# Transformer layer with mixed attention, gated convolutional feed-forward and gated per-layer embeddings

A Trainium2 kernel in Tile, and a series of changes to it. Each change is traced through the code, then its result is given.

The kernel runs one layer over 512 tokens of width 2048: attention, `w_out`, a gated convolutional feed-forward block and a gated embedding projection. Each fp32 operand of a weight matmul is split into a float32r high part by ACT and a low part by DVE, and three matmuls per product accumulate in PSUM; the gate, up and last gate matrices use a seven-product block scheme (`Product`, `Half`). Weight chunks pass through three `raw` slots and four `wh` and `wl` slots, driven by `advance_dma` and `advance_split`. Activations share 69 `pages` slots of one tag, and PSUM is divided into four "g" and four "m" banks. Generators in `bg` advance one step per `tick()` between matmul groups, evacuations wait one group in `later`, and the tracked reads and writes of each tile order the engines.

## The inputs

The reference program's inputs, by name, type and shape:

~~~text
x: float32 [1, 512, 2048]
p: float32 [1, 1, 512, 256]
attn_norm: float32 [1, 2048]
w_in: float32 [1, 2048, 6662]
fox_bf: float32 [1, 6]
lb_logits: float32 [1, 512]
hgrn_onorm: float32 [1, 128]
fox_qnorm: float32 [1, 128]
fox_knorm: float32 [1, 128]
moba_qnorm: float32 [1, 128]
moba_knorm: float32 [1, 128]
w_out: float32 [1, 2048, 2048]
ffn_norm: float32 [1, 2048]
w_gate: float32 [1, 2048, 5632]
w_up: float32 [1, 2048, 5632]
conv_w: float32 [1, 3, 5632]
conv_b: float32 [1, 5632]
w_down: float32 [1, 5632, 2048]
ple_norm: float32 [1, 2048]
w_ple_gate: float32 [1, 2048, 2048]
w_ple_proj: float32 [1, 256, 2048]
~~~

## The kernel

This version passes the check below. Parts that the changes do not touch are left out, as marked.

~~~python
import math
from contextlib import ExitStack
import concourse.bass as bass
import concourse.tile as tile
from concourse import mybir
from concourse._compat import with_exitstack
from concourse.masks import make_identity
F32 = mybir.dt.float32
F32R = mybir.dt.float32r
I32 = mybir.dt.int32
AF = mybir.ActivationFunctionType
ALU = mybir.AluOpType
AX = mybir.AxisListType
P = 128
T = 512
NT = T // P
D = 2048
KT = D // P
NB = 512
A_H, B_H, C_H = 4, 6, 6
D_FF = 5632
NJ = D_FF // NB
PLE = 256
EPS = 1e-6
TINY = 1e-30
NEG = -1e30
QSCALE = 128 ** -0.5
AQ, AFC, AI, AG = 0, 512, 1024, 1536
BQ, BK, BV, BF_ = 2048, 2816, 3584, 4352
CQ, CK, CV = 4358, 5126, 5894
CHUNK = 1056
class Group:
    def __init__(self, form, w, rows, cols, act, kts, evac, need=None, kpg=4, kpc=2, kgs=None, banks="gggg"):
        self.form, self.w, self.rows, self.cols, self.act = form, w, rows, cols, act
        self.n = sum(n for _, n in cols)
# ... lines 36 to 48 left out
):
    nc = tc.nc
    PE, ACT, DVE, POOL, SP = nc.tensor, nc.scalar, nc.vector, nc.gpsimd, nc.sync
# ... lines 52 to 54 left out
    wpool = ctx.enter_context(tc.tile_pool(name="wpool", bufs=4))
    pages = ctx.enter_context(tc.tile_pool(name="pages", bufs=69))
    cpool = ctx.enter_context(tc.tile_pool(name="cpool", bufs=1))
    spool = ctx.enter_context(tc.tile_pool(name="spool", bufs=40))
    dpool = ctx.enter_context(tc.tile_pool(name="dpool", bufs=1, space=bass.MemoryType.DRAM))
    gpsum = ctx.enter_context(tc.tile_pool(name="gpsum", bufs=4, space=bass.MemoryType.PSUM))
    mpsum = ctx.enter_context(tc.tile_pool(name="mpsum", bufs=4, space=bass.MemoryType.PSUM))
    bctx = ExitStack()
    bpool = bctx.enter_context(tc.tile_pool(name="bpool", bufs=1))
    ctx.enter_context(tc.manual_schedule())
    xp_ = {}
    def open_xpool():
        bctx.close()
        xp_["p"] = ctx.enter_context(tc.tile_pool(name="xpool", bufs=2, reuse_waits="tile"))
    def xtile(tag):
        return xp_["p"].tile([P, 1024], F32, tag=tag, name=name(tag))
    uid = [0]
    def name(s):
        uid[0] += 1
        return f"{s}_{uid[0]}"
    def page(s="pg", dt=F32):
        return pages.tile([P, NB], dt, tag="pg", name=name(s))
    def small(s="sm"):
        return spool.tile([P, 16], F32, tag="sm", name=name(s))
    def const(shape, s, dt=F32):
        return cpool.tile(shape, dt, tag=s, name=s)
    def mbank():
        return mpsum.tile([P, NB], F32, tag="m", name=name("m"))
# ... lines 83 to 89 left out
    def rsqrt(y, a, n):
        t = small("nt")
        POOL.tensor_tensor(y[:, :n], a[:, :n], neghalf[:, :n], op=ALU.pow)
        POOL.tensor_tensor(t[:, :n], y[:, :n], y[:, :n], op=ALU.mult)
        POOL.tensor_tensor(t[:, :n], t[:, :n], a[:, :n], op=ALU.mult)
        POOL.tensor_scalar(t[:, :n], t[:, :n], -0.5, 1.5, op0=ALU.mult, op1=ALU.add)
        POOL.tensor_tensor(y[:, :n], y[:, :n], t[:, :n], op=ALU.mult)
    groups = []
    bg = []
    later = []
    def tick():
        for g in list(bg):
            try:
                next(g)
            except StopIteration:
                bg.remove(g)
    def after(gen):
        def g():
            yield
            yield from gen
        bg.append(g())
    def drain(*gens):
        for g in gens:
            while g in bg:
                try:
                    next(g)
                except StopIteration:
                    bg.remove(g)
    chunks = []
    wstate = {"dma": 0, "split": 0, "pre": 0, "raws": 0}
    def raw_tile():
        wstate["raws"] += 1
        return wpool.tile([P, CHUNK], F32, tag="raw", name=name("raw"), bufs=3)
    def split_into(c, src, m):
        h = wpool.tile([P, CHUNK], F32R, tag="wh", name=name("wh"), bufs=4)
        l = wpool.tile([P, CHUNK], F32R, tag="wl", name=name("wl"), bufs=4)
        c.h_, c.l_ = h[:, :m], l[:, :m]
        ACT.copy(c.h_, src)
        DVE.tensor_tensor(c.l_, src, c.h_.bitcast(F32), op=ALU.subtract)
    class Chunk:
        raw_need = 1
        look = 3
        early = False
        def clear(self):
            return True
        def __init__(self, g, kts):
            self.g, self.kts, self.nk = g, kts, len(kts)
# ... lines 137 to 148 left out
        def pre(self):
            pass
        def split(self):
            m = self.nk * self.g.n
            split_into(self, self.raw[:, :m], m)
            self.raw = None
            wstate["raws"] -= 1
    class Pair:
        def __init__(self, w, ct, done):
            self.w, self.ct, self.done = w, ct, done
        def block(self, t, r, c):
            n0 = (self.ct + c) * P
            v = self.w.rearrange("(m r p) n -> r p m n", r=2, p=P)[r]
            SP.dma_start(t[:, :1024].rearrange("p (m n) -> p m n", m=8), v[:, :, n0 : n0 + P])
    OPERAND = dict(P1="A11", P2="A12", P3="S4", P4="A22", P5="S1", P6="S2", P7="S3")
    class Product:
        look = 4
        early = True
        def clear(self):
            return True
        def __init__(self, pair, kind):
            self.pair, self.kind = pair, kind
            self.raw_need = 1 if kind in ("P1", "P5", "P2") else 0
# ... lines 172 to 201 left out
        def split(self):
            p_ = self.pair
            src = dict(
                P1=lambda: p_.b11, P2=lambda: p_.b21, P3=lambda: p_.b22, P4=lambda: p_.t2, P5=lambda: p_.t1,
                P6=lambda: p_.t2, P7=lambda: p_.t3,
            )[self.kind]()
            split_into(self, src[:, :1024], 1024)
    class Half:
        look = 4
        def __init__(self, c, kind, h, after):
            self.c, self.kind, self.h, self.after = c, kind, h, after
            self.raw_need = 1 if kind in ("P5", "P2") else 0
            self.early = (c.c, kind, h) != (0, "P5", 1)
            self.ready = False
        def clear(self):
            return self.after is None or self.after.ready
        def block(self, t, r, s):
            n0 = self.c.c * NB + s * 256
            v = self.c.w.rearrange("(m r p) n -> r p m n", r=2, p=P)[r][:, 4 * self.h : 4 * self.h + 4, n0 : n0 + 256]
            SP.dma_start(t[:, :1024].rearrange("p (m n) -> p m n", m=4), v)
# ... lines 222 to 246 left out
        def split(self):
            g, h = self.c, self.h
            src = dict(P2=g.b21, P7=g.b12, P3=g.b22).get(self.kind, g.b1)[h]
            split_into(self, src[:, :1024], 1024)
            self.ready = True
            if self.kind == "P7":
                wstate["raws"] -= 1
    class Columns:
        def __init__(self, w, c):
            self.w, self.c = w, c
            self.b1, self.b12, self.b21, self.b22 = ([None] * 2 for _ in range(4))
            self.s = {}
            self.res = {}
    def advance_dma(upto, must=False):
        while wstate["dma"] < min(upto, len(chunks)):
            c = chunks[wstate["dma"]]
            if wstate["raws"] + c.raw_need > 3 or not c.clear():
                assert not must
                return
            c.dma()
            wstate["dma"] += 1
    def advance_split(upto):
        while wstate["split"] < min(upto, len(chunks)):
            n = wstate["split"]
            advance_dma(n + 1, True)
            ahead = n + 2 if n + 1 < len(chunks) and chunks[n + 1].early else n + 1
            advance_dma(ahead, True)
            while wstate["pre"] < min(ahead, len(chunks)):
                chunks[wstate["pre"]].pre()
                wstate["pre"] += 1
            chunks[n].split()
            wstate["split"] += 1
            advance_dma(n + 1 + chunks[n].look)
    def run_group(g, i, kts, cs, nxt):
# ... lines 281 to 287 left out
        for b in range(nb):
            if b < len(nxt):
                advance_split(nxt[b].i + 1)
            if i == 0:
                g.ps[b] = gpsum.tile([P, NB], F32, tag="g", name=name("g")) if g.banks[b] == "g" else mbank()
# ... lines 293 to 295 left out
            for c in cs:
                vh = c.h_.rearrange("p (k n) -> p k n", k=c.nk)
                vl = c.l_.rearrange("p (k n) -> p k n", k=c.nk)
                for k, kt in enumerate(c.kts):
                    ah, al = g.act(kt)
                    st = i == 0 and kt == kts[0]
                    sp = last and kt == kts[-1]
                    if g.form == 1:
                        wh, wl = vh[:, k, b * P : b * P + P], vl[:, k, b * P : b * P + P]
                        PE.matmul(ps, wh, ah, start=st, stop=False)
                        PE.matmul(ps, wh, al, start=False, stop=False)
                        PE.matmul(ps, wl, ah, start=False, stop=sp)
                    else:
                        o = ps[:, :n]
                        th, tl = ah[:, t * P : t * P + P], al[:, t * P : t * P + P]
                        ch, cl = vh[:, k, cc * NB : cc * NB + n], vl[:, k, cc * NB : cc * NB + n]
                        PE.matmul(o, th, ch, start=st, stop=False)
                        PE.matmul(o, th, cl, start=False, stop=False)
                        PE.matmul(o, tl, ch, start=False, stop=sp)
            while later:
                later.pop(0)()
            if last:
                later.append(lambda g=g, b=b, ps=ps: g.evac(b, ps))
            tick()
        if last:
            g.ps = None
    def run_product(c, ks):
        p_, kind = c.pair, c.kind
        if c.need:
            c.need(ks)
        advance_split(products[0, "P1"].i + 4 if ks[-1] < 7 else c.i + 3)
        m = T // 2
        if ks[0] > 0:
            pass
        elif kind == "P1":
            p_.x = gpsum.tile([P, NB], F32, tag="g", name=name("x"))
        elif kind == "P2":
            p_.y = mbank()
        elif kind == "P5":
            p_.z = mbank()
        ps = dict(P1="x", P6="x", P7="x", P4="x", P2="y", P5="z", P3="z")[kind]
        ps = getattr(p_, ps)[:, :m]
        st = kind in ("P1", "P2", "P5")
        vh = c.h_.rearrange("p (k n) -> p k n", k=8)
        vl = c.l_.rearrange("p (k n) -> p k n", k=8)
        for k in ks:
            ah, al = sop[OPERAND[kind], k]
            PE.matmul(ps, vh[:, k, :], ah, start=st and k == 0, stop=False, skip_group_check=not st)
            PE.matmul(ps, vh[:, k, :], al, start=False, stop=False, skip_group_check=not st)
            PE.matmul(ps, vl[:, k, :], ah, start=False, stop=k == 7, skip_group_check=not st)
            if k == 3:
                tick()
        while later:
            later.pop(0)()
        if ks[-1] == 7:
            later.append(lambda: evac_product(p_, kind))
        tick()
    def evac_product(p_, kind):
# ... lines 354 to 364 left out
        elif kind == "P7":
            ACT.copy(p_.s1, x)
            DVE.tensor_tensor(p_.u[1][:, m:], p_.z[:, :m], p_.s1, op=ALU.add)
        elif kind == "P4":
            ACT.copy(p_.u[0][:, m:], x)
        elif kind == "P3":
            DVE.tensor_tensor(p_.u[1][:, :m], p_.z[:, :m], p_.s2, op=ALU.add)
            p_.done(p_)
    def run_half(c):
        g, kind, h = c.c, c.kind, c.h
        if c.need:
            c.need(h)
        advance_split(c.i + 3)
        if kind == "P7" and h == 0 and g.c == 0:
            while later:
                later.pop(0)()
        if h == 0 and kind == "P1":
            g.x = gpsum.tile([P, NB], F32, tag="g", name=name("x"))
        elif h == 0 and kind == "P2":
            g.y = mbank()
        elif h == 0 and kind == "P5":
            g.z = mbank()
        ps = getattr(g, dict(P1="x", P6="x", P7="x", P4="x", P2="y", P5="z", P3="z")[kind])
        st = kind in ("P1", "P2", "P5")
        vh = c.h_.rearrange("p (k n) -> p k n", k=4)
        vl = c.l_.rearrange("p (k n) -> p k n", k=4)
        for k in range(4):
            ah, al = eop[OPERAND[kind], 4 * h + k]
            for t in range(2):
                o, a = ps[:, t * 256 : t * 256 + 256], slice(t * P, t * P + P)
                f = st and h == 0 and k == 0 and t == 0
                skip = t == 1 or not st
                PE.matmul(o, ah[:, a], vh[:, k, :], start=f, stop=False, skip_group_check=skip)
                PE.matmul(o, ah[:, a], vl[:, k, :], start=False, stop=False, skip_group_check=skip)
                PE.matmul(o, al[:, a], vh[:, k, :], start=False, stop=h == 1 and k == 3, skip_group_check=skip)
            if k == 1:
                tick()
        while later:
            later.pop(0)()
        if h == 1:
            later.append(lambda: evac_half(g, kind))
        tick()
    def evac_half(g, kind):
        if kind in ("P1", "P6", "P7"):
            g.s[kind] = page("ps")
            ACT.copy(g.s[kind], g.x)
        if kind in ("P2", "P7", "P3"):
            q, a, th, s = dict(P2=(g.__dict__.get("y"), "P1", 0, 0), P7=(g.z, "P7", 1, 1), P3=(g.z, "P6", 0, 1))[kind]
            u = page("pu")
            if kind == "P3" and g.c == 3:
                for i in range(2):
                    v = slice(i * 256, i * 256 + 256)
                    DVE.tensor_tensor(u[:, v], q[:, v], g.s[a][:, v], op=ALU.add)
                    for _ in finish_ple(g, u, th, s, u, [i]):
                        pass
                return
            DVE.tensor_tensor(u, q, g.s[a], op=ALU.add)
            after(finish_ple(g, u, th, s, u, [0, 1]))
        elif kind == "P4":
            bg.append(finish_ple(g, page("pu"), 1, 0, g.x, [0, 1]))
    eop = {}
    sop = {}
    products = {}
    def run_groups(on_start=None):
        flat = []
        for g in groups:
            if isinstance(g, Half):
                flat.append((g, 0, None, [g]))
                continue
            if isinstance(g, tuple):
                c, ks = g
                if ks[0] == 0:
                    c.i = len(chunks)
                    chunks.append(c)
                flat.append((c, 0, ks, [c]))
                continue
            for i, kts in enumerate(g.kgs):
                cs = []
                for a in range(0, len(kts), g.kpc):
                    c = Chunk(g, kts[a : a + g.kpc])
                    c.i = len(chunks)
                    chunks.append(c)
                    cs.append(c)
                flat.append((g, i, kts, cs))
        splice(flat)
        chunks[:] = []
        for g, i, kts, cs in flat:
            for c in cs:
                if c not in chunks[-8:]:
                    c.i = len(chunks)
                    chunks.append(c)
        on_start()
        for n, (g, i, kts, cs) in enumerate(flat):
            nxt = flat[n + 1][3] if n + 1 < len(flat) else []
            if isinstance(g, Product):
                run_product(g, kts)
            elif isinstance(g, Half):
                run_half(g)
            else:
                run_group(g, i, kts, cs, nxt)
        while later:
            later.pop(0)()
        while bg:
            tick()
    def rows_to_columns(parts, t):
        n = sum(r for _, r in parts)
# ... lines 471 to 483 left out
    def rows(ap, r):
        return ap.rearrange("o (r c) -> (o r) c", c=P) if r > 1 else ap
    xp = [[None] * 4 for _ in range(4)]
    xk = [None] * 4
    def load_xk(kt):
        xk[kt] = page("x").rearrange("p (t c) -> p t c", t=4)
        SP.dma_start(xk[kt], x[:, kt * P : kt * P + P].rearrange("(t p) c -> p t c", p=P))
    def load_x(c):
        for t in range(NT):
            xp[t][c] = page("x")
            SP.dma_start(xp[t][c], x[t * P : t * P + P, c * NB : c * NB + NB])
# ... lines 495 to 520 left out
    class Act:
        def __init__(self, gain):
            self.gain = gain
            self.h, self.l = [None] * KT, [None] * KT
# ... lines 525 to 529 left out
            self.stats = 0
        def get(self, kt):
            return self.h[kt], self.l[kt]
        def turn(self, kt, src):
            c, o = kt // 4, (kt % 4) * P
            ps = mbank()
            for t in range(NT):
                s = src[t][c][:, o : o + P] if c or src is not xp else xk[kt][:, t, :]
                PE.transpose(ps[:, t * P : t * P + P], s, ident)
            self.h[kt], self.l[kt] = page("ah", F32R), page("al", F32R)
            gk = self.gain[:, kt : kt + 1]
            ACT.activation(self.h[kt], ps, AF.Copy, scale=gk)
            DVE.scalar_tensor_tensor(
                self.l[kt], ps, gk, self.h[kt].bitcast(F32), op0=ALU.mult, op1=ALU.subtract
            )
            self.done += 1
        def stat(self, t, c, src):
            junk = page("junk")
            ACT.activation(junk, src[t][c], AF.Square, accum_out=self.ss[:, t, 3 + c : 4 + c])
        def finish(self):
            a = small("a")
            DVE.tensor_reduce(a[:, :4], self.ss, axis=AX.X, op=ALU.add)
            POOL.tensor_scalar(a[:, :4], a[:, :4], 1.0 / D, EPS, op0=ALU.mult, op1=ALU.add)
            rsqrt(self.rstd, a, 4)
            self.stats = 1
        def broadcast(self):
            dg = page("dg")
            for t in range(NT):
                DVE.tensor_scalar(dg[:, t * P : t * P + P], ident, self.rstd[:, t : t + 1], None, op0=ALU.mult)
            yield
            yield
            ps = mbank()
            for t in range(NT):
                PE.matmul(ps[:, t * P : t * P + P], ones, dg[:, t * P : t * P + P], start=True, stop=True)
            self.rb = page("rb") if self is aT else const([P, NB], "rb")
            yield
            DVE.tensor_copy(self.rb, ps)
        def stat_gen(self, src, c):
            for t in range(NT):
                self.stat(t, c, src)
                yield
        def turn_gen(self, src, c):
            yield
            for k in range(4):
                self.turn(4 * c + k, src)
                yield
        def finish_gen(self, rb):
            self.finish()
            yield
            if rb:
                yield from self.broadcast()
                yield
    aT, cT, eT = Act(g_attn), Act(g_ffn), Act(g_ple)
    def need_turned(act):
        def need(kts):
            while act.done <= kts[-1]:
                assert bg
                tick()
        return need
# ... lines 589 to 603 left out
    def level_masks():
        for h in (1, 2, 4, 8, 16, 32, 64):
# ... lines 606 to 618 left out
            if key == 0:
                state["mi"] = pages.tile([P, NB], I32, tag="pg", name=name("mi"))
# ... lines 621 to 624 left out
    def evac_ai(b, ps):
        a_v[b] = page("av")
        ACT.activation(a_v[b], ps, AF.Copy, scale=aT.rstd[:, b : b + 1])
    def evac_aq(b, ps):
        a_q[b] = page("aq")
        DVE.tensor_tensor(a_q[b], ps, aT.rb, op=ALU.mult)
        ACT.activation(a_q[b], a_q[b], AF.Silu)
# ... lines 632 to 643 left out
    def evac_ag(b, ps):
        a_g[b] = page("ag")
        ACT.activation(a_g[b], ps, AF.Silu, scale=aT.rstd[:, b : b + 1])
# ... lines 647 to 757 left out
    def fox_constants():
        fox["bf"] = const([P, B_H], "bf")
        SP.dma_start(fox["bf"], fox_bf.to_broadcast([P, B_H]))
        fox["z"] = const([P, 4, B_H], "foxz")
        yield
    def fox_gates():
# ... lines 764 to 789 left out
        fox["d"] = dpool.tile([B_H, T], F32, tag="fd", name="fd")
# ... lines 791 to 799 left out
    def moba_constants():
        di, dm = pages.tile([P, NB], I32, tag="pg", name="di"), page("dm")
# ... lines 802 to 808 left out
    def evac_qk(u, key):
        def evac(b, ps):
            t = page("nat")
            ACT.copy(t, ps)
            u.setdefault(key, [None] * 4)[b] = t
            if b == 3:
                g = prep(u, key)
                u["prep" + key] = g
                bg.append(g)
        return evac
    def evac_v(u, lo, n, gates=False, last=True):
        def evac(b, ps):
            v = u.setdefault("v", [None] * 4)
# ... lines 822 to 890 left out
    def attention(u):
# ... lines 892 to 907 left out
        def split(h):
            parts[h] = []
            for t in (u["qT"][h], u["kT"][h]):
                th, tl = page("th", F32R), page("tl", F32R)
                ACT.copy(th, t)
                DVE.tensor_tensor(tl, t, th.bitcast(F32), op=ALU.subtract)
                parts[h] += [th, tl]
# ... lines 915 to 969 left out
        def normalise(n):
            h, i = tiles[n]
            b, s = Pt[n][:, : (i + 1) * P], sums.pop(n)
            DVE.reciprocal(s[:, 2:3], s[:, 1:2])
            DVE.tensor_scalar(b, b, s[:, 2:3], None, op0=ALU.mult)
        def turn(n):
            h, i = tiles[n]
            Tp[n] = mbank()
            for j in range(i + 1):
                PE.transpose(Tp[n][:, j * P : j * P + P], Pt[n][:, j * P : j * P + P], ident)
            Pt[n] = None
        def turned(n):
            h, i = tiles[n]
            if i == 0:
                pts[h] = [bpool.tile([P, 4, T], F32R, tag=s, name=name(s)) for s in ("pth", "ptl")]
# ... lines 985 to 1039 left out
    def split_mix(kts):
        for kt in kts:
            mixh[kt], mixl[kt] = page("mh", F32R), page("ml", F32R)
            ACT.copy(mixh[kt], mix[kt])
            DVE.tensor_tensor(mixl[kt], mix[kt], mixh[kt].bitcast(F32), op=ALU.subtract)
            mix[kt] = None
            yield
    hp = [[None] * 4 for _ in range(4)]
    def load_h(c):
        for t in range(NT):
            hp[t][c] = page("h")
            SP.dma_start(hp[t][c], x[t * P : t * P + P, c * NB : c * NB + NB])
            yield
    def evac_o1(c):
        def evac(b, ps):
            DVE.tensor_tensor(hp[b][c], ps, hp[b][c], op=ALU.add)
        return evac
    def evac_o2(c, lo, n):
        def evac(b, ps):
            v = hp[b][c][:, lo : lo + n]
            DVE.tensor_tensor(v, ps[:, :n], v, op=ALU.add)
            if b == 3:
# ... lines 1062 to 1064 left out
                if lo + n == NB:
                    bg.append(stats_store(c))
        return evac
    hd = {}
    ready = []
    state["operands"] = -1
    spages = {}
    def operands_all():
        for kps in ((0, 1), (2, 3), (4, 5), (6,), (7,)):
            while kps[-1] not in ready:
                yield
            yield from operands(kps, g_ffn, sop)
            state["operands"] = kps[-1]
    def stats_store(c):
        while state["operands"] < 2 * c + 1:
            yield
        for t in range(NT):
            cT.stat(t, c, hp)
            hd[t, c] = dpool.tile([P, NB], F32, tag=name("hd"), name=name("hd"))
            SP.dma_start(hd[t, c], hp[t][c])
            yield
        if c == 3:
            yield from cT.finish_gen(True)
            state["rb"] = 1
    def operands(kps, gain, dst):
        m, n = T // 2, len(kps)
        if n > 1 and dst is eop and kps[0] == 6:
            at = [[page("at").rearrange("p (i t) -> p i t", i=2) for _ in range(2)] for _ in range(2)]
        else:
            if n > 1:
                at = [xtile("T").rearrange("p (i t) -> p i t", i=2) for _ in range(2)]
            elif kps[0] == 6:
                t = xtile("T").rearrange("p (r i t) -> p r i t", r=2, i=1)
                at = [t[:, r, :, :] for r in range(2)]
            else:
                at = [page("at").rearrange("p (i t) -> p i t", i=1) for _ in range(2)]
            at = [[t[:, :, :m], t[:, :, m:]] for t in at]
        for k in range(2 * n):
            kt = 2 * kps[0] + k
            c, o = kt // 4, kt % 4 * P
            ps = mbank()
            for t in range(NT):
                PE.transpose(ps[:, t * P : t * P + P], hp[t][c][:, o : o + P], ident)
            for j in range(2):
                ACT.activation(
                    at[k % 2][j][:, k // 2, :], ps[:, j * m : j * m + m], AF.Copy, scale=gain[:, kt : kt + 1]
                )
            if k % 2 and n > 1:
                yield
        (a11, a21), (a12, a22) = at
        while n == 1 and kps[0] == 6 and "mixed" not in state:
            yield
        temps = []
        if n == 1 and kps[0] == 6:
            t = xtile("b22").rearrange("p (k i t) -> p k i t", k=4, i=1)
            temps = [t[:, k, :, :] for k in range(4)]
        def temp(a, b, op):
            t = temps.pop() if temps else page("st").rearrange("p (i t) -> p i t", i=2)[:, :n, :]
            DVE.tensor_tensor(t, a, b, op=op)
            return t
        def whole(s, key):
            key = s, key, kps[0] // 2, id(dst)
            if key not in spages:
                spages[key] = page(s, F32R).rearrange("p (i t) -> p i t", i=2)
            i = kps[0] % 2
            return spages[key][:, i : i + n, :]
        def high(key, src):
            h = whole("sh", key)
            ACT.copy(h, src)
            return key, src, h
        def low(key, src, h):
            l = whole("sl", key)
            DVE.tensor_tensor(l, src, h.bitcast(F32), op=ALU.subtract)
            for i in range(n):
                dst[key, kps[i]] = h[:, i, :], l[:, i, :]
        p1 = high("A11", a11)
        s1 = temp(a21, a22, ALU.add)
        p5 = high("S1", s1)
        low(*p1)
        s2 = temp(s1, a11, ALU.subtract)
        p2 = high("A12", a12)
        low(*p5)
        low(*p2)
        yield
        p6 = high("S2", s2)
        s3 = temp(a11, a21, ALU.subtract)
        p7 = high("S3", s3)
        low(*p6)
        s4 = temp(a12, s2, ALU.subtract)
        low(*p7)
        p4 = high("A22", a22)
        p3 = high("S4", s4)
        low(*p4)
        low(*p3)
        yield
    def need_operands(kind):
        def need(ks):
            while (OPERAND[kind], ks[-1]) not in sop:
                tick()
        return need
    def stats_then(act, c, rb):
        yield from act.stat_gen(hp, c)
        if c == 3:
            yield from act.finish_gen(rb)
    conv = {}
    gg = {}
    hid = {}
    def conv_constants():
        r = lambda ap: ap.rearrange("o (r c) -> (o r) c", c=P)
        n = D_FF // P
        conv["w01"], conv["w2b"] = const([P, 2 * n], "cw01"), const([P, 2 * n], "cw2b")
        yield from rows_to_columns([(r(conv_w[0][0:1]), n), (r(conv_w[0][1:2]), n)], conv["w01"])
        yield
        yield from rows_to_columns([(r(conv_w[0][2:3]), n), (r(conv_b), n)], conv["w2b"])
        yield
    def conv_col(k, ct):
        n = D_FF // P
        if k < 2:
            return conv["w01"][:, k * n + ct : k * n + ct + 1]
        return conv["w2b"][:, (k - 2) * n + ct : (k - 2) * n + ct + 1]
    NC = D_FF // P
    cur = {}
    gates = {}
    hdd = {}
    steps = []
    def gate_done(p_):
        for i in range(2):
            gates[p_.ct + i] = p_.u[i]
            steps.append(lambda ct=p_.ct + i: gate_norm(ct))
            steps.append(lambda ct=p_.ct + i: gate_conv(ct))
    def up_done(p_):
        for i in range(2):
            steps.append(lambda ct=p_.ct + i, u=p_.u[i]: hidden(ct, u))
    zs = {}
    def gate_norm(ct):
        zs[ct] = page("z")
        g = gates[ct]
        DVE.tensor_tensor(zs[ct], g, cT.rb, op=ALU.mult)
        ACT.activation(g, zs[ct], AF.Identity, scale=conv_col(2, ct), bias=conv_col(3, ct))
    def gate_conv(ct):
        g, z = gates[ct], zs.pop(ct)
        DVE.scalar_tensor_tensor(
            g[:, 1:], z[:, : T - 1], conv_col(1, ct), g[:, 1:], op0=ALU.mult, op1=ALU.add
        )
        DVE.scalar_tensor_tensor(
            g[:, 2:], z[:, : T - 2], conv_col(0, ct), g[:, 2:], op0=ALU.mult, op1=ALU.add
        )
        ACT.activation(g, g, AF.Gelu_apprx_tanh)
    def hidden(ct, u):
        DVE.tensor_tensor(u, gates.pop(ct), u, op=ALU.mult)
        hdd[ct] = dpool.tile([P, T], F32, tag=name("hid"), name=name("hid"))
        def store():
            yield
            SP.dma_start(hdd[ct], u)
            state["stored"] = ct
        after(store())
    def step_all():
        while "rb" not in state:
            yield
        while "down" not in state or steps:
            if steps:
                steps.pop(0)()
            for _ in range(1 if "down" in state else 4):
                yield
    def hid_split(kt):
        u = page("hid")
        SP.dma_start(u, hdd[kt])
        for _ in range(4):
            yield
        hh, hl = page("hh", F32R), page("hl", F32R)
        ACT.copy(hh, u)
        yield
        DVE.tensor_tensor(hl, u, hh.bitcast(F32), op=ALU.subtract)
        hid[kt] = hh, hl
    def split_all(wide):
        for kt in range(NC):
            while kt > cur["kt"] + (5 if wide else 9) or kt not in hdd:
                yield
            bg.append(hid_split(kt))
            for _ in range(3 if wide else kt % 2):
                yield
    def load_h2(cs):
        for c in cs:
            for t in range(NT):
                hp[t][c] = page("h")
                SP.dma_start(hp[t][c], hd[t, c])
                yield
    def need_hidden(kts):
        while kts[-1] not in hid:
            assert bg
            tick()
        cur["kt"] = kts[-1]
    hd2 = {}
    state["e"] = -1
    def e_store(c):
        yield from eT.stat_gen(hp, c)
        while state["e"] < c:
            yield
        for t in range(NT):
            hd2[t, c] = dpool.tile([P, NB], F32, tag=name("hd"), name=name("hd"))
            SP.dma_start(hd2[t, c], hp[t][c])
        if c == 3:
            yield from eT.finish_gen(False)
            state["rstd"] = 1
    def evac_down(cs):
        def evac(b, ps):
            c, t = cs[b // 4], b % 4
            DVE.scalar_tensor_tensor(
                hp[t][c], ps, cT.rstd[:, t : t + 1], hp[t][c], op0=ALU.mult, op1=ALU.add
            )
            if t == 3:
                bg.append(e_store(c))
                turns.append(c)
                if c == 1:
                    bg.append(turn_all())
        return evac
    turns = []
    def turn_all():
        for c in range(4):
            while c not in turns:
                yield
            yield from operands((2 * c, 2 * c + 1), g_ple, eop)
            state["e"] = c
    ph, pl = [None] * 2, [None] * 2
    pp = {}
    def load_p():
        pt = xtile("b22").rearrange("p (k n) -> p k n", k=2)
        pt = [pt[:, k, :] for k in range(2)]
        for t in range(NT):
            SP.dma_start(pt[t // 2][:, (t % 2) * PLE : (t % 2) * PLE + PLE], p[t * P : t * P + P, :])
        yield
        yield
        for k in range(2):
            ps = mbank()
            for t in range(NT):
                o = (t % 2) * PLE + k * P
                PE.transpose(ps[:, t * P : t * P + P], pt[t // 2][:, o : o + P], ident)
            ph[k], pl[k] = page("ph", F32R), page("pl", F32R)
            ACT.copy(ph[k], ps)
            DVE.tensor_tensor(pl[k], ps, ph[k].bitcast(F32), op=ALU.subtract)
            yield
    ppd = {}
    def evac_pp(c):
        def evac(b, ps):
            t = page("ppe")
            if b % 2 == 0:
                ACT.copy(t, ps)
            else:
                DVE.tensor_copy(t, ps)
            ppd[b, c] = dpool.tile([P, NB], F32, tag=name("ppd"), name=name("ppd"))
            SP.dma_start(ppd[b, c], t)
        return evac
    def load_ple(g, th, s):
        r = []
        for src in (ppd, hd2):
            v = page("pp").rearrange("p (i n) -> p i n", i=2)
            for i in range(2):
                SP.dma_start(v[:, i, :], src[2 * th + i, g.c][:, s * 256 : s * 256 + 256])
            r.append(v)
        g.res[th, s] = r
    def finish_ple(g, u, th, s, src, tiles):
        while "rstd" not in state:
            yield
        q, h = g.res[th, s]
        u, src = (v.rearrange("p (i n) -> p i n", i=2) for v in (u, src))
        for i in tiles:
            b = 2 * th + i
            ACT.activation(u[:, i, :], src[:, i, :], AF.Sigmoid, scale=eT.rstd[:, b : b + 1])
        yield
        v = slice(tiles[0], tiles[-1] + 1)
        DVE.tensor_tensor(u[:, v, :], u[:, v, :], q[:, v, :], op=ALU.mult)
        DVE.tensor_tensor(u[:, v, :], u[:, v, :], h[:, v, :], op=ALU.add)
        yield
        for i in tiles:
            b, n0 = 2 * th + i, g.c * NB + s * 256
            SP.dma_start(out[b * P : b * P + P, n0 : n0 + 256], u[:, i, :])
# ... lines 1341 to 1343 left out
    def once(fn):
        done = []
        def need(kts):
            if not done:
                done.append(1)
                fn()
        return need
# ... lines 1351 to 1354 left out
    def evac_ag_last(b, ps):
        evac_ag(b, ps)
        if b == 3:
            state["ag"] = 1
# ... lines 1359 to 1382 left out
        def need(kts, c=c):
            if c == 0 and kts[0] == 0:
                drain(units[0]["attn"])
                bg.append(split_mix([8, 9, 10, 11]))
                bg.append(load_h(0))
            if c == 0 and kts[0] == 4:
                drain(units[1]["attn"])
            while c == 0 and mixh[kts[-1]] is None:
                tick()
            if c < 3 and kts[0] == 8:
                bg.append(load_h(c + 1))
        o = order1 if c == 0 else order1[:8]
        groups.append(Group(2, w_out, krow, [(c * NB, NB)], mk, o, evac_o1(c), need=need))
    for c, lo, n in ((0, 0, NB), (1, 0, NB), (2, 0, NB), (3, 0, NB // 2), (3, NB // 2, NB // 2)):
        def need(kts, c=c, lo=lo):
            if c == 0:
                drain(units[2]["attn"])
                open_xpool()
                bg.append(conv_constants())
            elif lo and kts[0] == 12:
                state["mixed"] = 1
        o = order2[4:] if c == 0 else order2
        groups.append(
            Group(2, w_out, krow, [(c * NB + lo, n)], mk, o, evac_o2(c, lo, n), need=need, kpc=2 if n == NB else 4)
        )
    pairs = []
    for q in range(NC // 2):
        pairs.append(Pair(w_gate, 2 * q, gate_done))
        pairs.append(Pair(w_up, 2 * q, up_done))
    order = [(0, k, range(7)) for k in ("P1", "P5", "P2")] + [(0, k, [7]) for k in ("P1", "P5")]
    order += [(0, "P6"), (0, "P2", [7]), (0, "P7"), (1, "P1"), (0, "P4"), (0, "P3")]
    for r in range(1, len(pairs)):
        if r < len(pairs) - 1:
            order += [(r, "P5"), (r, "P6"), (r, "P2"), (r, "P7"), (r + 1, "P1"), (r, "P4"), (r, "P3")]
        else:
            for kind in ("P5", "P6", "P2", "P7"):
                order.insert(-1, (r, kind))
            order += [(r, "P4"), (r, "P3")]
    for r, kind, *ks in order:
        if (r, kind) not in products:
            c = products[r, kind] = Product(pairs[r], kind)
            c.need = None
            if r == 0:
                c.need = need_operands(kind)
            if (r, kind) == (1, "P1"):
                c.need = lambda ks: bg.append(step_all())
            if (r, kind) == (len(pairs) - 1, "P7"):
                def begin_down(ks):
                    cur["kt"] = -1
                    bg.append(split_all(True))
                c.need = begin_down
        groups.append((products[r, kind], list(ks[0]) if ks else list(range(8))))
    for cs in ((0, 1), (2,), (3,)):
        def need(kts, cs=cs):
            if kts[0] == 0:
                state["down"] = 1
                if cs[0]:
                    cur["kt"] = -1
                    hid.clear()
                    bg.append(split_all(False))
            if cs[0] == 2 and kts[0] == 4:
                bg.append(load_p())
            if NC - 8 < kts[0] <= NC - 4 and kts[0] % 4 == 0:
                bg.append(load_h2(cs))
            need_hidden(kts)
        two = len(cs) > 1
        second = groups[-1]
        groups.append(
            Group(2, w_down, krow, [(cs[0] * NB, len(cs) * NB)], hid.__getitem__, list(range(NC)), evac_down(cs),
                  need=need, kpg=2 if two else 4, kpc=1 if two else 2, banks="mmmmgggg" if two else "gggg")
        )
    proj = [
        Group(2, w_ple_proj, krow, [(c * NB, NB)], lambda kt: (ph[kt], pl[kt]), [0, 1], evac_pp(c), banks="mmmm")
        for c in range(4)
    ]
    def splice(flat):
        at = [n for n, (g, i, kts, cs) in enumerate(flat) if g is second]
        for c in (3, 2, 1, 0):
            g = proj[c]
            flat.insert(at[2 * c + 4], (g, 0, [0, 1], [Chunk(g, [0, 1])]))
    cols = [Columns(w_ple_gate, c) for c in range(4)]
    order = [(0, "P1", 0), (0, "P2", 0), (0, "P5", 0), (0, "P1", 1), (0, "P5", 1), (0, "P6", 0), (0, "P6", 1)]
    order += [(0, "P7", 0), (0, "P7", 1), (0, "P2", 1)]
    for c in range(4):
        if c:
            order += [(c, k, h) for k, h in (
                ("P5", 0), ("P5", 1), ("P6", 0), ("P6", 1), ("P2", 0), ("P7", 0), ("P7", 1), ("P2", 1)
            )]
        order += [(c, "P4", 0), (c, "P4", 1), (c, "P3", 0), (c, "P3", 1)]
        if c < 3:
            order[-2:-2] = [(c + 1, "P1", 0), (c + 1, "P1", 1)]
    halves = {}
    when = {("P6", 1): (1, 1), ("P7", 0): (0, 0), ("P4", 0): (1, 0), ("P3", 0): (0, 1)}
    for c, kind, h in order:
        last = dict(P1=(c - 1, "P4", h), P3=(c, "P7", h), P6=(c - 1, "P3", h)).get(kind)
        k = halves[c, kind, h] = Half(cols[c], kind, h, halves.get(last))
        def need(h, c=c, kind=kind):
            while (OPERAND[kind], 4 * h + 3) not in eop:
                tick()
            if (kind, h) in when:
                load_ple(cols[c], *when[kind, h])
        k.need = need
        groups.append(k)
    def start():
        load_g_attn()
# ... lines 1488 to 1492 left out
        load_xk(3)
        advance_split(1)
        aT.turn(0, xp)
        def stat_k(kt):
            sq = page("sq")
            ACT.activation(sq, xk[kt].rearrange("p t c -> p (t c)"), AF.Square)
            DVE.tensor_reduce(aT.ss[:, :, kt], sq.rearrange("p (t c) -> p t c", t=4), axis=AX.X, op=ALU.add)
        plan = {}
        def at(n, fn, *args):
            plan.setdefault(n, []).append((fn, args))
        for i in (1, 2, 3):
# ... lines 1504 to 1512 left out
        def first_steps():
            for n in range(28):
                for fn, args in plan.get(n, ()):
                    fn(*args)
                yield
            yield from aT.finish_gen(True)
            yield from level_masks()
# ... lines 1520 to 1522 left out
_INS = ['x', 'p', 'attn_norm', 'w_in', 'fox_bf', 'lb_logits', 'hgrn_onorm', 'fox_qnorm', 'fox_knorm',
        'moba_qnorm', 'moba_knorm', 'w_out', 'ffn_norm', 'w_gate', 'w_up', 'conv_w', 'conv_b', 'w_down',
        'ple_norm', 'w_ple_gate', 'w_ple_proj']
_OUTS = [((1, 512, 2048), 'float32')]
def kernel(**inputs):
# ... lines 1528 to 1534 left out
    for name in _INS:
        a = _np.ascontiguousarray(inputs[name])
        arrays[f"in_{name}_dram"] = a
        args.append(nc.dram_tensor(f"in_{name}_dram", a.shape, _mybir.dt.from_np(a.dtype), kind="ExternalInput").ap())
    for i, (shape, dtype) in enumerate(_OUTS):
        dt = _mybir.dt.from_np(_np.dtype(dtype))
        args.append(nc.dram_tensor(f"out_{i}_dram", shape, dt, kind="ExternalOutput").ap())
# ... lines 1542 to 1547 left out
~~~

## The check

Each version is built for the chip and then run in the instruction-level simulator with its race detector on. The run must end, and the outputs must be finite and agree with the reference within bounds. A version can fail by a data race (a PSUM bank conflict among them), a semaphore race, a deadlock, NaN or inf, wrong values, a read of memory that it has not written, or a refusal by the build. The simulator fills memory that was never written with NaN and refuses most reads of bytes that still belong to an earlier tile. Tile gives a tile its slot at its first write; tiles of one tag take their slots in the order in which the code first writes them, while other ready work may be reordered; a deadlock over slots is found when the kernel is built.

## Change 1, to the kernel above

~~~diff
--- before.py
+++ after.py
@@ -388,17 +388,24 @@
         st = kind in ("P1", "P2", "P5")
         vh = c.h_.rearrange("p (k n) -> p k n", k=4)
         vl = c.l_.rearrange("p (k n) -> p k n", k=4)
-        for k in range(4):
+        end = (g.c, kind, h) == (3, "P4", 1)
+        for k, t in [(k, t) for t in range(2) for k in range(4)] if end else [(k, t) for k in range(4) for t in range(2)]:
             ah, al = eop[OPERAND[kind], 4 * h + k]
-            for t in range(2):
-                o, a = ps[:, t * 256 : t * 256 + 256], slice(t * P, t * P + P)
-                f = st and h == 0 and k == 0 and t == 0
-                skip = t == 1 or not st
-                PE.matmul(o, ah[:, a], vh[:, k, :], start=f, stop=False, skip_group_check=skip)
-                PE.matmul(o, ah[:, a], vl[:, k, :], start=False, stop=False, skip_group_check=skip)
-                PE.matmul(o, al[:, a], vh[:, k, :], start=False, stop=h == 1 and k == 3, skip_group_check=skip)
-            if k == 1:
+            o, a = ps[:, t * 256 : t * 256 + 256], slice(t * P, t * P + P)
+            f = st and h == 0 and k == 0 and t == 0
+            skip = t == 1 or not st
+            PE.matmul(o, ah[:, a], vh[:, k, :], start=f, stop=False, skip_group_check=skip)
+            PE.matmul(o, ah[:, a], vl[:, k, :], start=False, stop=False, skip_group_check=skip)
+            PE.matmul(o, al[:, a], vh[:, k, :], start=False, stop=h == 1 and k == 3, skip_group_check=skip)
+            if (k, t) == (1, 1):
                 tick()
+            if end and k == 3:
+                while later:
+                    later.pop(0)()
+                for _ in finish_ple(g, page("pu"), 1, 0, g.x, [t]):
+                    pass
+        if end:
+            return
         while later:
             later.pop(0)()
         if h == 1:
@@ -411,13 +418,6 @@
         if kind in ("P2", "P7", "P3"):
             q, a, th, s = dict(P2=(g.__dict__.get("y"), "P1", 0, 0), P7=(g.z, "P7", 1, 1), P3=(g.z, "P6", 0, 1))[kind]
             u = page("pu")
-            if kind == "P3" and g.c == 3:
-                for i in range(2):
-                    v = slice(i * 256, i * 256 + 256)
-                    DVE.tensor_tensor(u[:, v], q[:, v], g.s[a][:, v], op=ALU.add)
-                    for _ in finish_ple(g, u, th, s, u, [i]):
-                        pass
-                return
             DVE.tensor_tensor(u, q, g.s[a], op=ALU.add)
             after(finish_ple(g, u, th, s, u, [0, 1]))
         elif kind == "P4":
~~~

The last run of "P4" for column 3 now loops over `t` outside `k` and finishes each half of `g.x` inline through `finish_ple`, while column 3's "P3" takes the common deferred path. Two things are to be checked: whether `finish_ple` reads only columns of `g.x` whose accumulation has ended, and whether column 3's "P3" result reaches `out` through `later` and `bg` after the early `return`.

With `end` true the loop runs `k` = 0..3 for `t` = 0, then for `t` = 1. Matmuls of `t` write `ps[:, t * 256 : t * 256 + 256]`, three per `k`, so at `(k, t)` = (3, 0) all 12 are issued and "P4" `h` = 0 ran before. `finish_ple(..., g.x, [t])` reads `src[:, i, :]` with `i` = `t`, the same 256 columns. The `t` = 1 matmuls touch the same bank, so they are ordered behind that ACT read; `st` is false, so no start flag clears anything. `g.res[1, 0]` was loaded at "P4" `h` = 0. "rstd" is set a few ticks after operand S4 is complete, which column 0's "P3" needed over 30 halves earlier, two ticks each. Only finished sums are read, and the inline loop ends.

At the `return`, `later` is empty, since `k == 3` drained it. "P3" follows; its `h` = 1 run appends `evac_half`. `run_groups` pops it: `u` receives `g.z` plus `g.s["P6"]`, `after` queues `finish_ple`, and `while bg` steps it through its `SP.dma_start` to `out`. The result arrives.

Verdict: it passes the check.

Result: the version passed the check.

## Change 2, on top of change 1

~~~diff
--- before.py
+++ after.py
@@ -323,7 +323,7 @@
         p_, kind = c.pair, c.kind
         if c.need:
             c.need(ks)
-        advance_split(products[0, "P1"].i + 4 if ks[-1] < 7 else c.i + 3)
+        advance_split(products[0, "P1"].i + dict(P1=2, P5=3, P2=4)[kind] if ks[-1] < 7 else c.i + 3)
         m = T // 2
         if ks[0] > 0:
             pass
@@ -412,11 +412,11 @@
             later.append(lambda: evac_half(g, kind))
         tick()
     def evac_half(g, kind):
-        if kind in ("P1", "P6", "P7"):
+        if kind in ("P1", "P6", "P7") or kind == "P5" and g.c == 0:
             g.s[kind] = page("ps")
-            ACT.copy(g.s[kind], g.x)
+            ACT.copy(g.s[kind], g.z if kind == "P5" else g.x)
         if kind in ("P2", "P7", "P3"):
-            q, a, th, s = dict(P2=(g.__dict__.get("y"), "P1", 0, 0), P7=(g.z, "P7", 1, 1), P3=(g.z, "P6", 0, 1))[kind]
+            q, a, th, s = dict(P2=(g.__dict__.get("y"), "P1", 0, 0), P7=(g.s.get("P5", g.z), "P7", 1, 1), P3=(g.z, "P6", 0, 1))[kind]
             u = page("pu")
             DVE.tensor_tensor(u, q, g.s[a], op=ALU.add)
             after(finish_ple(g, u, th, s, u, [0, 1]))
~~~

The first pair's products now split fewer weight chunks ahead, and column 0 copies `g.z` after "P5" into a page that its "P7" evacuation reads instead. Two things are to be checked: whether each product's `h_` and `l_` are written before `run_product` uses them, and whether the page `g.s["P5"]` finds a slot among the 69 and holds `g.z` before "P3" adds to it.

Let n be `products[0, "P1"].i`. By `order`, "P1", "P5", "P2", "P6" are chunks n to n+3, and `advance_split(upto)` splits every index below `upto`. The first runs now pass n+2, n+3 and n+4, each above the product's own index n, n+1, n+2. The `[7]` runs reuse these tiles. Until "P6" four tiles fill the four `wh` and `wl` slots; its call with n+6 adds two, which take the slots of "P1" and "P5", whose `[7]` matmuls are already issued. Every `h_` and `l_` is written before its use.

"P5" `h` = 1 appends `evac_half`, and the "P6" `h` = 0 run pops it: both halves of `g.z` are summed, and column 0's "P3" comes after "P4" and column 1's "P1". The copy precedes the addition. `eop` owns 7 operands × 4 pairs × 2 = 56 pages. Until "P7" is evacuated there are four `g.s` pages, four from two `load_ple` calls and one `u`: 65, or 69 with four `hp` pages; the last block's `at` and `st` pages have their last reads issued before the "P5" `h` = 1 run. A slot exists, and that evacuation is the page's last reader.

Verdict: it passes the check.

Result: the version passed the check.

## Change 3, on top of change 1

~~~diff
--- before.py
+++ after.py
@@ -446,7 +446,6 @@
                     chunks.append(c)
                     cs.append(c)
                 flat.append((g, i, kts, cs))
-        splice(flat)
         chunks[:] = []
         for g, i, kts, cs in flat:
             for c in cs:
@@ -456,6 +455,8 @@
         on_start()
         for n, (g, i, kts, cs) in enumerate(flat):
             nxt = flat[n + 1][3] if n + 1 < len(flat) else []
+            if isinstance(g, Group) and nxt and not isinstance(nxt[0], Chunk):
+                nxt = [f[3][0] for f in flat[n + 1 : n + 4]]
             if isinstance(g, Product):
                 run_product(g, kts)
             elif isinstance(g, Half):
@@ -556,8 +557,8 @@
             dg = page("dg")
             for t in range(NT):
                 DVE.tensor_scalar(dg[:, t * P : t * P + P], ident, self.rstd[:, t : t + 1], None, op0=ALU.mult)
-            yield
-            yield
+            for _ in range(2 if self is aT else 6):
+                yield
             ps = mbank()
             for t in range(NT):
                 PE.matmul(ps[:, t * P : t * P + P], ones, dg[:, t * P : t * P + P], start=True, stop=True)
@@ -1088,34 +1089,28 @@
             state["rb"] = 1
     def operands(kps, gain, dst):
         m, n = T // 2, len(kps)
-        if n > 1 and dst is eop and kps[0] == 6:
-            at = [[page("at").rearrange("p (i t) -> p i t", i=2) for _ in range(2)] for _ in range(2)]
+        scarce = n == 1 and kps[0] == 6 and dst is sop
+        if n > 1:
+            at = [xtile("T").rearrange("p (i t) -> p i t", i=2) for _ in range(2)]
+        elif scarce:
+            t = xtile("T").rearrange("p (r i t) -> p r i t", r=2, i=1)
+            at = [t[:, r, :, :] for r in range(2)]
         else:
-            if n > 1:
-                at = [xtile("T").rearrange("p (i t) -> p i t", i=2) for _ in range(2)]
-            elif kps[0] == 6:
-                t = xtile("T").rearrange("p (r i t) -> p r i t", r=2, i=1)
-                at = [t[:, r, :, :] for r in range(2)]
-            else:
-                at = [page("at").rearrange("p (i t) -> p i t", i=1) for _ in range(2)]
-            at = [[t[:, :, :m], t[:, :, m:]] for t in at]
+            at = [page("at").rearrange("p (i t) -> p i t", i=1) for _ in range(2)]
         for k in range(2 * n):
             kt = 2 * kps[0] + k
             c, o = kt // 4, kt % 4 * P
             ps = mbank()
             for t in range(NT):
                 PE.transpose(ps[:, t * P : t * P + P], hp[t][c][:, o : o + P], ident)
-            for j in range(2):
-                ACT.activation(
-                    at[k % 2][j][:, k // 2, :], ps[:, j * m : j * m + m], AF.Copy, scale=gain[:, kt : kt + 1]
-                )
+            ACT.activation(at[k % 2][:, k // 2, :], ps, AF.Copy, scale=gain[:, kt : kt + 1])
             if k % 2 and n > 1:
                 yield
-        (a11, a21), (a12, a22) = at
-        while n == 1 and kps[0] == 6 and "mixed" not in state:
+        (a11, a21), (a12, a22) = [(t[:, :, :m], t[:, :, m:]) for t in at]
+        while scarce and "mixed" not in state:
             yield
         temps = []
-        if n == 1 and kps[0] == 6:
+        if scarce:
             t = xtile("b22").rearrange("p (k i t) -> p k i t", k=4, i=1)
             temps = [t[:, k, :, :] for k in range(4)]
         def temp(a, b, op):
@@ -1257,9 +1252,9 @@
     hd2 = {}
     state["e"] = -1
     def e_store(c):
+        while state["e"] < c:
+            yield
         yield from eT.stat_gen(hp, c)
-        while state["e"] < c:
-            yield
         for t in range(NT):
             hd2[t, c] = dpool.tile([P, NB], F32, tag=name("hd"), name=name("hd"))
             SP.dma_start(hd2[t, c], hp[t][c])
@@ -1283,7 +1278,8 @@
         for c in range(4):
             while c not in turns:
                 yield
-            yield from operands((2 * c, 2 * c + 1), g_ple, eop)
+            for kps in [(2 * c, 2 * c + 1)] if c < 3 else [(6,), (7,)]:
+                yield from operands(kps, g_ple, eop)
             state["e"] = c
     ph, pl = [None] * 2, [None] * 2
     pp = {}
@@ -1432,34 +1428,35 @@
                     bg.append(split_all(True))
                 c.need = begin_down
         groups.append((products[r, kind], list(ks[0]) if ks else list(range(8))))
+    def proj(c, banks, again):
+        def need(kts):
+            if again:
+                cur["kt"] = -1
+                hid.clear()
+                bg.append(split_all(False))
+            while pl[1] is None:
+                tick()
+        return Group(
+            2, w_ple_proj, krow, [(c * NB, NB)], lambda kt: (ph[kt], pl[kt]), [0, 1], evac_pp(c), need=need, banks=banks
+        )
     for cs in ((0, 1), (2,), (3,)):
         def need(kts, cs=cs):
             if kts[0] == 0:
                 state["down"] = 1
-                if cs[0]:
-                    cur["kt"] = -1
-                    hid.clear()
-                    bg.append(split_all(False))
-            if cs[0] == 2 and kts[0] == 4:
+            if cs[0] == 0 and kts[0] == 20:
                 bg.append(load_p())
             if NC - 8 < kts[0] <= NC - 4 and kts[0] % 4 == 0:
                 bg.append(load_h2(cs))
             need_hidden(kts)
         two = len(cs) > 1
-        second = groups[-1]
+        if not two:
+            groups.append(proj(cs[0] - 2, "mmmm", True))
         groups.append(
             Group(2, w_down, krow, [(cs[0] * NB, len(cs) * NB)], hid.__getitem__, list(range(NC)), evac_down(cs),
                   need=need, kpg=2 if two else 4, kpc=1 if two else 2, banks="mmmmgggg" if two else "gggg")
         )
-    proj = [
-        Group(2, w_ple_proj, krow, [(c * NB, NB)], lambda kt: (ph[kt], pl[kt]), [0, 1], evac_pp(c), banks="mmmm")
-        for c in range(4)
-    ]
-    def splice(flat):
-        at = [n for n, (g, i, kts, cs) in enumerate(flat) if g is second]
-        for c in (3, 2, 1, 0):
-            g = proj[c]
-            flat.insert(at[2 * c + 4], (g, 0, [0, 1], [Chunk(g, [0, 1])]))
+    groups.append(proj(2, "gggg", False))
+    groups.append(proj(3, "gggg", False))
     cols = [Columns(w_ple_gate, c) for c in range(4)]
     order = [(0, "P1", 0), (0, "P2", 0), (0, "P5", 0), (0, "P1", 1), (0, "P5", 1), (0, "P6", 0), (0, "P6", 1)]
     order += [(0, "P7", 0), (0, "P7", 1), (0, "P2", 1)]
@@ -1468,8 +1465,10 @@
             order += [(c, k, h) for k, h in (
                 ("P5", 0), ("P5", 1), ("P6", 0), ("P6", 1), ("P2", 0), ("P7", 0), ("P7", 1), ("P2", 1)
             )]
-        order += [(c, "P4", 0), (c, "P4", 1), (c, "P3", 0), (c, "P3", 1)]
-        if c < 3:
+        if c == 3:
+            order += [(c, "P3", 0), (c, "P3", 1), (c, "P4", 0), (c, "P4", 1)]
+        else:
+            order += [(c, "P4", 0), (c, "P4", 1), (c, "P3", 0), (c, "P3", 1)]
             order[-2:-2] = [(c + 1, "P1", 0), (c + 1, "P1", 1)]
     halves = {}
     when = {("P6", 1): (1, 1), ("P7", 0): (0, 0), ("P4", 0): (1, 0), ("P3", 0): (0, 1)}
~~~

The projection groups leave `splice` for fixed places around the `w_down` passes, `load_p` starts in the first pass, and `operands`, `e_store`, `broadcast` and the last column's order are reworked. Two things are to be checked: whether the 69 `pages` slots cover `ph`, `pl`, restarted `split_all` and `turn_all` together, and whether splits ahead through `nxt` fit the `wh`, `wl` and `raw` slots.

`turn_all` starts only after the first pass, and the restarted `split_all` belongs to a projection behind it, so inside that pass neither adds to `pages`; `ph` and `pl` are written only from `ps`. `nxt` grows only in front of a `Product` or `Half`, where the running entry has one chunk: 1 + 3 = 4 `wh` and `wl` slots, with `advance_dma` holding raws to three. Neither place decides.

The first pass has `banks="mmmmgggg"`: at `i == 0` its `b` = 0..3 take all four "m" slots and keep them until `evac_down`, after `kt` 43. `load_p` now enters `bg` at `kts[0] == 20`, entry 10 of 0..21. Eight ticks follow there, and its third step calls `mbank()` for `PE.transpose`: a fifth tile for four slots, waiting for that evacuation. `ph[0]` waits for the transpose. Tag "pg" is first written in code order, so `hh` and `hl` of `kt` 27 to 43, held back by `cur["kt"] + 5`, stand behind `ph[0]`. The last matmuls need them, and the evacuation needs those matmuls. The circle is closed.

Verdict: it deadlocks.

Result: the version deadlocked.

~~~text
DeadlockException: Deadlock detected!
Tile m_2888_18711 (needed by I-18712, InstMatmult from kernel.py::1297) is waiting for a slot of tag 'm' of pool 'mpsum' (bufs=4); all of that tag's slots are held by m_2742_17923, m_2748_17942, m_2751_17955, m_2754_17965.
If the tiles on a line above must be live at the same time, raise bufs= for their tag or give some of them another tag.
  line 1541, in kernel: with _tile.TileContext(nc) as tc:
~~~

## Change 4, on top of change 1

~~~diff
--- before.py
+++ after.py
@@ -446,7 +446,6 @@
                     chunks.append(c)
                     cs.append(c)
                 flat.append((g, i, kts, cs))
-        splice(flat)
         chunks[:] = []
         for g, i, kts, cs in flat:
             for c in cs:
@@ -456,6 +455,8 @@
         on_start()
         for n, (g, i, kts, cs) in enumerate(flat):
             nxt = flat[n + 1][3] if n + 1 < len(flat) else []
+            if isinstance(g, Group) and nxt and not isinstance(nxt[0], Chunk):
+                nxt = [f[3][0] for f in flat[n + 1 : n + 4]]
             if isinstance(g, Product):
                 run_product(g, kts)
             elif isinstance(g, Half):
@@ -556,8 +557,8 @@
             dg = page("dg")
             for t in range(NT):
                 DVE.tensor_scalar(dg[:, t * P : t * P + P], ident, self.rstd[:, t : t + 1], None, op0=ALU.mult)
-            yield
-            yield
+            for _ in range(2 if self is aT else 6):
+                yield
             ps = mbank()
             for t in range(NT):
                 PE.matmul(ps[:, t * P : t * P + P], ones, dg[:, t * P : t * P + P], start=True, stop=True)
@@ -1088,34 +1089,28 @@
             state["rb"] = 1
     def operands(kps, gain, dst):
         m, n = T // 2, len(kps)
-        if n > 1 and dst is eop and kps[0] == 6:
-            at = [[page("at").rearrange("p (i t) -> p i t", i=2) for _ in range(2)] for _ in range(2)]
+        scarce = n == 1 and kps[0] == 6 and dst is sop
+        if n > 1:
+            at = [xtile("T").rearrange("p (i t) -> p i t", i=2) for _ in range(2)]
+        elif scarce:
+            t = xtile("T").rearrange("p (r i t) -> p r i t", r=2, i=1)
+            at = [t[:, r, :, :] for r in range(2)]
         else:
-            if n > 1:
-                at = [xtile("T").rearrange("p (i t) -> p i t", i=2) for _ in range(2)]
-            elif kps[0] == 6:
-                t = xtile("T").rearrange("p (r i t) -> p r i t", r=2, i=1)
-                at = [t[:, r, :, :] for r in range(2)]
-            else:
-                at = [page("at").rearrange("p (i t) -> p i t", i=1) for _ in range(2)]
-            at = [[t[:, :, :m], t[:, :, m:]] for t in at]
+            at = [page("at").rearrange("p (i t) -> p i t", i=1) for _ in range(2)]
         for k in range(2 * n):
             kt = 2 * kps[0] + k
             c, o = kt // 4, kt % 4 * P
             ps = mbank()
             for t in range(NT):
                 PE.transpose(ps[:, t * P : t * P + P], hp[t][c][:, o : o + P], ident)
-            for j in range(2):
-                ACT.activation(
-                    at[k % 2][j][:, k // 2, :], ps[:, j * m : j * m + m], AF.Copy, scale=gain[:, kt : kt + 1]
-                )
+            ACT.activation(at[k % 2][:, k // 2, :], ps, AF.Copy, scale=gain[:, kt : kt + 1])
             if k % 2 and n > 1:
                 yield
-        (a11, a21), (a12, a22) = at
-        while n == 1 and kps[0] == 6 and "mixed" not in state:
+        (a11, a21), (a12, a22) = [(t[:, :, :m], t[:, :, m:]) for t in at]
+        while scarce and "mixed" not in state:
             yield
         temps = []
-        if n == 1 and kps[0] == 6:
+        if scarce:
             t = xtile("b22").rearrange("p (k i t) -> p k i t", k=4, i=1)
             temps = [t[:, k, :, :] for k in range(4)]
         def temp(a, b, op):
@@ -1257,9 +1252,9 @@
     hd2 = {}
     state["e"] = -1
     def e_store(c):
+        while state["e"] < c:
+            yield
         yield from eT.stat_gen(hp, c)
-        while state["e"] < c:
-            yield
         for t in range(NT):
             hd2[t, c] = dpool.tile([P, NB], F32, tag=name("hd"), name=name("hd"))
             SP.dma_start(hd2[t, c], hp[t][c])
@@ -1283,7 +1278,8 @@
         for c in range(4):
             while c not in turns:
                 yield
-            yield from operands((2 * c, 2 * c + 1), g_ple, eop)
+            for kps in [(2 * c, 2 * c + 1)] if c < 3 else [(6,), (7,)]:
+                yield from operands(kps, g_ple, eop)
             state["e"] = c
     ph, pl = [None] * 2, [None] * 2
     pp = {}
@@ -1432,34 +1428,39 @@
                     bg.append(split_all(True))
                 c.need = begin_down
         groups.append((products[r, kind], list(ks[0]) if ks else list(range(8))))
+    def again():
+        cur["kt"] = -1
+        hid.clear()
+        bg.append(split_all(False))
+    def proj(c, banks, ahead):
+        def need(kts):
+            if ahead:
+                again()
+            while pl[1] is None:
+                tick()
+        return Group(
+            2, w_ple_proj, krow, [(c * NB, NB)], lambda kt: (ph[kt], pl[kt]), [0, 1], evac_pp(c), need=need, banks=banks
+        )
     for cs in ((0, 1), (2,), (3,)):
         def need(kts, cs=cs):
             if kts[0] == 0:
                 state["down"] = 1
-                if cs[0]:
-                    cur["kt"] = -1
-                    hid.clear()
-                    bg.append(split_all(False))
+                if cs[0] == 2:
+                    again()
             if cs[0] == 2 and kts[0] == 4:
                 bg.append(load_p())
             if NC - 8 < kts[0] <= NC - 4 and kts[0] % 4 == 0:
                 bg.append(load_h2(cs))
             need_hidden(kts)
         two = len(cs) > 1
-        second = groups[-1]
+        if cs[0] == 3:
+            groups.append(proj(0, "mmmm", True))
         groups.append(
             Group(2, w_down, krow, [(cs[0] * NB, len(cs) * NB)], hid.__getitem__, list(range(NC)), evac_down(cs),
                   need=need, kpg=2 if two else 4, kpc=1 if two else 2, banks="mmmmgggg" if two else "gggg")
         )
-    proj = [
-        Group(2, w_ple_proj, krow, [(c * NB, NB)], lambda kt: (ph[kt], pl[kt]), [0, 1], evac_pp(c), banks="mmmm")
-        for c in range(4)
-    ]
-    def splice(flat):
-        at = [n for n, (g, i, kts, cs) in enumerate(flat) if g is second]
-        for c in (3, 2, 1, 0):
-            g = proj[c]
-            flat.insert(at[2 * c + 4], (g, 0, [0, 1], [Chunk(g, [0, 1])]))
+    for c in (1, 2, 3):
+        groups.append(proj(c, "gggg", False))
     cols = [Columns(w_ple_gate, c) for c in range(4)]
     order = [(0, "P1", 0), (0, "P2", 0), (0, "P5", 0), (0, "P1", 1), (0, "P5", 1), (0, "P6", 0), (0, "P6", 1)]
     order += [(0, "P7", 0), (0, "P7", 1), (0, "P2", 1)]
@@ -1468,8 +1469,10 @@
             order += [(c, k, h) for k, h in (
                 ("P5", 0), ("P5", 1), ("P6", 0), ("P6", 1), ("P2", 0), ("P7", 0), ("P7", 1), ("P2", 1)
             )]
-        order += [(c, "P4", 0), (c, "P4", 1), (c, "P3", 0), (c, "P3", 1)]
-        if c < 3:
+        if c == 3:
+            order += [(c, "P3", 0), (c, "P3", 1), (c, "P4", 0), (c, "P4", 1)]
+        else:
+            order += [(c, "P4", 0), (c, "P4", 1), (c, "P3", 0), (c, "P3", 1)]
             order[-2:-2] = [(c + 1, "P1", 0), (c + 1, "P1", 1)]
     halves = {}
     when = {("P6", 1): (1, 1), ("P7", 0): (0, 0), ("P4", 0): (1, 0), ("P3", 0): (0, 1)}
~~~

`splice` goes: one projection group runs before the last `w_down` pass and three after it, with `nxt`, `operands`, `e_store`, `broadcast` and column 3's order reworked. Two things are to be checked: whether chunks split early through `nxt` fit the `wh`, `wl` and `raw` slots, and whether the `pages` slots cover `again()` in the projection's `need` beside the `at` and `st` pages of `turn_all`.

`not isinstance(nxt[0], Chunk)` holds at two entries: the last `w_out` one, before "P1", "P5", "P2", and `proj(3)`, before three halves. Each has one chunk: four kts with `kpc=4`, or two with `kpc=2`. That makes 1 + 3 = 4 `wh` and `wl` tiles, and the next split takes the finished entry's slot. `advance_dma` admits a load only while `wstate["raws"] + c.raw_need` is within 3, and loads keep chunk order. The chunks fit.

At `again()` in the projection, `eop` owns 2 × 14 pages and block 2 adds 14, its `at` being "T" tiles. With `ph`, `pl` (4) and `hp` column 2 (4) that is 50. `cur["kt"] = -1` admits `kt` 0..8, nine `u` pages each exchanged for `hh` and `hl`: 18, so 68 of 69, or 69 until the last `u` is read. The `st` pages come at ticks 3 and 4, while `hh` starts at tick 6. Later windows again span nine kts beyond the running group, whose pages its own matmuls release. After the pass: 56 + 4 + 4, two `at` and, when S4 is formed, three `st`: 69. The pages suffice.

Verdict: it passes the check.

Result: the version passed the check.
